# A change to a kernel

A Trainium2 kernel in raw Bass. Each change is traced through the code before it is run; then its result is given, and at the end why.

## The inputs

From the reference program:

~~~python
D_MODEL = 1024
BATCH = 1
SEQ = 256
DEPTH = 2
HEAD_DIM = 64
N_MIXERS = 2
DSW_GROUPS = ((128, 1), (512, 4), (2048, 16))
DSW_N_GROUPS = len(DSW_GROUPS)
DSW_HEADS_PER_GROUP = D_MODEL // (2 * HEAD_DIM)
DSW_HEADS = DSW_N_GROUPS * DSW_HEADS_PER_GROUP
DSW_OUT_WIDTH = DSW_HEADS_PER_GROUP * HEAD_DIM
MOBA_HEADS = D_MODEL // HEAD_DIM
MOBA_BLOCK = 256
MOBA_TOPK = 3
MOBA_Q_CHUNK = 32
D_FF = 4 * D_MODEL
REL_BUCKETS = 32
REL_MAX_DISTANCE = 2048
BIAS_HEADS = max(DSW_HEADS, MOBA_HEADS)
N_A_LAYERS = (DEPTH + 1) // 2
N_B_LAYERS = DEPTH // 2
EPS = 1e-6
NEG = -1e30
SCALE = HEAD_DIM ** -0.5
CTX_LEN = 256
GRID_W = 64
ROPE_THETA = 10000.0
QBLK = 128
A_HEADS = (D_MODEL // 2) // HEAD_DIM
A_KV_HEADS = A_HEADS // 4
A_WIDTH = A_HEADS * HEAD_DIM
B_WIDTH = D_MODEL - A_WIDTH
CONV_WIDTH = 31
AB_IN = A_WIDTH + 2 * A_KV_HEADS * HEAD_DIM + 2 * B_WIDTH
C_HEADS = (D_MODEL // 2) // HEAD_DIM
C_KV_HEADS = C_HEADS // 4
C_WIDTH = C_HEADS * HEAD_DIM
WINDOW = 128
def setup_inputs(seed=0):
    out = dict(first_inputs(seed))
    for name, value in second_inputs(seed + 1).items():
        if name != "x":
            out[name + "_2"] = value
    return out
def setup_inputs(seed=0):
    import zlib
    import numpy as np
    out = dict(_drawn_inputs(seed))
    spreads = {}
    factors = {'norm_mix': 4.647,
     'norm_ffn': 3.232,
     'a_q_gain': 8.0,
     'a_k_gain': 8.0,
     'b_q_gain': 8.0,
     'b_k_gain': 8.0,
     'ctx_2': 3.723,
     'mod_b_2': 2.802,
     'ln1_g_2': 8.0,
     'ln2_g_2': 5.759,
     'q_norm_a_2': 8.0,
     'k_norm_a_2': 8.0,
     'conv_b_2': 8.0,
     'conv_ln_g_2': 8.0,
     'conv_ln_b_2': 8.0,
     'q_norm_c_2': 8.0,
     'k_norm_c_2': 22.826,
     'sink_c_2': 8.0,
     'pool_scale_2': 8.0,
     'rt_grp_b_2': 8.0,
     'rt_exp_b_2': 8.0}
    for name, (base, spread) in spreads.items():
        noise = np.random.default_rng([zlib.crc32(name.encode()), seed]).standard_normal(out[name].shape)
        drawn = base * np.exp(spread * noise) if base else spread * noise
        out[name] = jnp.asarray(drawn.astype(out[name].dtype))
    for name, factor in factors.items():
        out[name] = (out[name] * factor).astype(out[name].dtype)
    return out
~~~

## The kernel

This version passes the check below. Parts that the changes do not touch are left out, as marked.

~~~python
from contextlib import ExitStack
import numpy as np
import concourse.bass as bass
from concourse import mybir
def Record(**fields):
    return type("Record", (), fields)
F32, I32, U32 = mybir.dt.float32, mybir.dt.int32, mybir.dt.uint32
ALU, ACT, AX = mybir.AluOpType, mybir.ActivationFunctionType, mybir.AxisListType.X
P = 128
D = 1024
KD = D // P
SEQ = CTX = 256
HD = 64
SCALE = HD ** -0.5
EPS = 1e-6
NEG = -1e30
BANK = 512
# ... lines 18 to 20 left out
A_HEADS, B_HEADS = NG * GH, 16
BUCKETS, MAX_DIST = 32, 2048
TOEP = 384
D_FF = 4 * D
FF_TILES = D_FF // BANK
MOD_N = 6 * D // BANK
TAPS = 31
# ... lines 28 to 34 left out
MOD_STEPS = 2 * KD - 1
# ... lines 36 to 57 left out
    parts["slot"] = np.tile(np.arange(CAP), (P, 1))
# ... lines 59 to 61 left out
    parts["first"] = np.tile(EG - np.arange(EG), (P, 1))
    parts["full"] = np.tile(CAP * np.arange(1, FULL + 1), (P, 1))
# ... lines 64 to 69 left out
    col = 0
# ... lines 71 to 74 left out
    table = np.concatenate([np.asarray(a, np.float32).reshape(P, -1) for a in parts.values()], 1)
# ... lines 76 to 83 left out
    diag = np.zeros((BUCKETS, 3 * TOEP), np.float32)
# ... lines 85 to 113 left out
VROWS = _row
N_VLOADS = len(VEC) + 8
N_VACT = 8
# ... lines 117 to 120 left out
        self.used, self.next = [0] * RING, 0
    def tiles(self, n, trips=1):
# ... lines 123 to 133 left out
    def __init__(self, eng, sem, start=0):
        self.eng, self.sem, self.n = eng, sem, start
# ... lines 136 to 138 left out
    def wait(self):
        self.eng.wait_ge(self.sem, self.n)
def build(nc, ins, out):
    ctx = ExitStack()
    with ctx:
# ... lines 144 to 146 left out
        def sem(name):
            return ctx.enter_context(nc.semaphore(name))
# ... lines 149 to 151 left out
        def shared(kind, **totals):
            if kind not in kinds:
                kinds[kind] = (sems(kind, " ".join(totals)), {n: 0 for n in totals})
            sem_set, base = kinds[kind]
            before = Record(**base)
            for n, total in totals.items():
                base[n] += total
            return sem_set, before
# ... lines 160 to 162 left out
        hx = sb("hx", [P, 2, D])
        xn = sb("xn", [P, 2, D])
# ... lines 165 to 169 left out
        convw = sb("convw", [P, 4, TAPS])
# ... lines 171 to 173 left out
        small = sb("small", [P, 144])
# ... lines 175 to 177 left out
        PS = ctx.enter_context(nc.psum_tensor("PS", [P, 8, BANK], F32))
        def C(name):
            a, b = CONST[name]
            return const[:, a:b]
        ident = C("ident")
# ... lines 183 to 192 left out
        XL = area(0, KD, SEQ)
        def vcol(name, i=0, n=1):
            return vec[:, VEC[name] + i:VEC[name] + i + n]
        def w8(tile, n=BANK):
            return ring[:, tile.slot, 0:KD * n].rearrange("p (k n) -> p k n", k=KD)
# ... lines 198 to 204 left out
        R = Ring()
        T_aqkv = R.tiles(9)
        T_awo = R.tiles(1)
        T_ffn = [None, None]
# ... lines 209 to 229 left out
        full = [sem(f"tile_full{s}") for s in range(RING)]
        used = [sem(f"tile_used{s}") for s in range(RING)]
        def use(tile, i=0):
            return i * tile.per + tile.first
        def tile_full(eng, tile, i=0):
# ... lines 235 to 253 stand in the diff
            for s, v in events:
                eng.wait_ge(s, v)
        def pe_norm(pe, n):
            for t in range(2):
                pe.wait_ge(n.s.norm, n.b.norm + t + 1)
                for k in range(KD):
                    col = (k % 2) * SEQ + t * P
# ... lines 261 to 271 stand in the diff
            for s, v in n.ready:
                act.wait_ge(s, v)
# ... lines 274 to 280 left out
        def act_norm(act, n, table_ready=()):
            act_norm_sums(act, n)
            at(act, *table_ready)
            norm_out(act, n, 0)
# ... lines 285 to 293 left out
        def dve_norm(dve, n, between=None):
            dve_norm_rows(dve, n)
            if between:
                between()
            norm_out(dve, n, 1)
        def norm_out(eng, n, half):
            for k in range(4 * half, 4 * half + 4):
                if k % 2 == 0:
                    eng.wait_ge(n.s.turned, n.b.turned + k // 2 + 1)
                src, dst = PS[:, n.bank + k // 2, (k % 2) * SEQ:(k % 2 + 1) * SEQ], n.dst[:, k, :]
# ... lines 304 to 323 stand in the diff
                unit.last = not hold and (u == len(units) - 1 or units[u + 1].tile is not unit.tile)
                if unit.last:
                    unit.done = (used[unit.tile.slot], unit.tile.first + 1)
                else:
                    products += 1
                    unit.done = (s.product, b.product + products)
                unit.free = []
                if unit.qk:
                    unit.n, n_qk = n_qk, n_qk + 1
                    unit.free.append((s.norm, b.norm + n_qk))
                if unit.v is not None:
                    n_v += 1
                    unit.free.append((s.value, b.value + n_v))
            q.qks = [u for u in units if u.qk]
            q.done = [(s.out, b.out + n_qk), (s.value, b.value + n_v)]
            return q
        def unit(tile, t, width=BANK, qk=None, v=None, v_src=0):
# ... lines 341 to 357 stand in the diff
            if between:
                between()
            if waiting:
                pe_turn_heads(pe, q, waiting)
        def pe_turn_heads(pe, q, w):
# ... lines 363 to 368 left out
            mm.then_inc(q.s.turned, 1)
        def act_qkv(act, q):
            waiting = []
            for u, w in enumerate(q.units):
# ... lines 373 to 379 stand in the diff
                        act.wait_ge(q.s.sum, q.b.sum + w.n - 1)
# ... lines 381 to 387 stand in the diff
                    waiting.append(w)
            if waiting:
                act_heads_out(act, q, waiting.pop())
        def act_heads_out(act, q, w):
            act.wait_ge(q.s.turned, q.b.turned + w.n + 1)
# ... lines 393 to 397 left out
        def stat(i, n):
            return small[:, 16 + (i * 2 + n % 2) * 8:24 + (i * 2 + n % 2) * 8]
        def dve_qkv(dve, q, between=None):
            own = own_steps(dve)
            for u, w in enumerate(q.units):
# ... lines 403 to 418 left out
                if w.qk.rope is None:
                    for c in range(w.qk.dup):
                        ins = dve.tensor_tensor(dst[:, :, c, :], src, inv, ALU.mult)
# ... lines 422 to 436 left out
                for c in range(w.qk.dup):
                    ins = dve.tensor_tensor(dst[:, :, c, :], r[1], r[2], ALU.add)
# ... lines 439 to 441 left out
        def paired_attention(steps, ready, probs, turned, turned_bank, score_bank, score_bufs, out_bank, biased=True,
                             sinks=None):
# ... lines 444 to 459 left out
        def pe_pairs(pe, a, between=None):
# ... lines 461 to 507 left out
        def act_pairs(act, a, between=None):
# ... lines 509 to 537 left out
        def dve_pairs(dve, a, between=None):
# ... lines 539 to 581 left out
        def proj_stage(src, units, ready, temp=None, bank=lambda u: u % 8):
# ... lines 583 to 594 left out
        def pe_proj(pe, x, first=0):
            at(pe, *x.ready)
            for u, w in enumerate(x.units):
                if u < first:
                    continue
                tile_full(pe, w.tile)
                if u >= 8:
                    pe.wait_ge(x.s.added, x.b.added + u - 7)
                for i, (k, rhs) in enumerate(w.terms):
                    mm = pe.matmul(PS[:, x.bank(u), :], x.src(k)[:, w.t * P:(w.t + 1) * P], rhs,
                                   start=(i == 0), stop=(i == len(w.terms) - 1))
                mm.then_inc(w.done[0], 1)
        def pe_proj_part(pe, x, u, first, last):
            w = x.units[u]
            tile_full(pe, w.tile)
            for i in range(first, last):
                k, rhs = w.terms[i]
                mm = pe.matmul(PS[:, x.bank(u), :], x.src(k)[:, w.t * P:(w.t + 1) * P], rhs,
                               start=(i == 0), stop=(i == len(w.terms) - 1))
            if last == len(w.terms):
                mm.then_inc(w.done[0], 1)
        def dve_proj(dve, x, units=None):
            for u, w in enumerate(x.units):
                if units is not None and u not in units:
                    continue
                gated = x.temp[:, u % 2, :]
                at(dve, w.done)
                src = PS[:, x.bank(u), :]
                if w.gate is not None:
                    dve.tensor_tensor(gated, src, w.gate, ALU.mult).then_inc(x.s.gated, 1)
# ... lines 625 to 641 stand in the diff
                    if not isinstance(j, int) or j:
                        pe.wait_ge(s.relu, b0.relu + 2 * j - 1 + b)
                    for c in (2 * b, 2 * b + 1):
                        for k in range(KD):
# ... lines 646 to 652 stand in the diff
                for t in range(2):
                    for h in range(2):
                        for c in range(4):
# ... lines 656 to 661 stand in the diff
                for tile in tiles:
                    tile_used(pe, tile, i)
                for g in range(4):
                    mm = pe.matmul(PS[32 * g:32 * g + 32, 2 + half, :], ones[:, 0:32], macc[half][:, g, :],
# ... lines 666 to 673 stand in the diff
            for j in range(1, FF_TILES - 3):
# ... lines 675 to 696 left out
        def act_ffn(act, f, tail=None):
            s, b0 = f.s, f.b
            for j in range(FF_TILES):
                if tail and j == FF_TILES - 1:
                    act.wait_ge(s.mod_sum, b0.mod_sum + MOD_N // 2)
                    tail()
                tile, i = ffn_tile(f.t, j)
                for b in range(2):
# ... lines 705 to 715 stand in the diff
                    dve.wait_ge(s.relu, b0.relu + 2 * j + b + 1)
                    dve.tensor_tensor(hiddenT[:, j % 2, 2 * b:2 * b + 2, :].rearrange("p a b -> p (a b)"),
                                      relu[:, b, :], relu[:, b, :], ALU.mult).then_inc(s.hidden, 1)
            def mod_part(r, b, tile, i, ks):
                base = b0.mod_step + (2 * r + b) * MOD_STEPS
                for k in ks:
                    for v in range(2):
# ... lines 723 to 725 left out
                        else:
                            dve.wait_ge(s.mod_step, base + n - 1)
                            ins = dve.scalar_tensor_tensor(acc, w, silu_c[:, k, v:v + 1], acc, ALU.mult, ALU.add)
# ... lines 729 to 749 left out
            if rows:
                rows()
# ... lines 752 to 762 stand in the diff
                if r:
                    pool.wait_ge(s.mod_row, b0.mod_row + r)
                for b in range(2):
                    cols = slice((2 * r + b) * BANK, (2 * r + b + 1) * BANK)
                    pool.dma_start(modbias[64 * b:64 * b + 64, :],
                                   ins["mod_b_2"][f.l:f.l + 1, cols].to_broadcast([64, BANK])).then_inc(s.mod_bias, 16)
                pool.wait_ge(s.mod_row, b0.mod_row + r + 1)
                for b in range(2):
                    cols = slice((2 * r + b) * BANK, (2 * r + b + 1) * BANK)
                    pool.dma_start(mod_d[f.l, :, cols], modrow[64 * b:64 * b + 64:32, :]).then_inc(s.mod_out, 16)
# ... lines 773 to 779 stand in the diff
            for t in range(2):
# ... lines 781 to 787 stand in the diff
                for t in range(2):
                    scores, values, keys = [], [[], []], P * (t + 1)
                    for g in range(groups):
                        c = g * GH // 2 + p
                        for u in range(2):
                            half = slice(u * HD, (u + 1) * HD)
                            scores.append((u, g * keys, qkT[half, c, t * P:(t + 1) * P], qkT[half, k_pair0 + c, 0:keys]))
                            values[u] += [v[:, kt, (2 * c + u) * HD:(2 * c + u + 1) * HD] for kt in range(t + 1)]
                    steps.append(Record(scores=scores, values=values, width=groups * keys,
                                         bias=[bias_of(p, u)[:, :, SEQ - keys:SEQ] for u in range(2)],
# ... lines 798 to 806 left out
        at_a = paired_attention(
            paired_steps(GH // 2, NG, 12, v_a, lambda p, u: bias_bufs_a[p % 3][:, u],
                         lambda p: [(s_bias[p % 3], 32 * (p // 3 + 1))], ot_a),
            q_a.done, lambda i, u: area(W0 + 1536 * (i % 2) + 768 * u, 768)[:, 0:NG * P * (i % 2 + 1)],
            [area(W0 + 3072, wide)], lambda j: 4, lambda i, u: 2 * u, 1, 7)
# ... lines 812 to 822 stand in the diff
            for t in range(2):
# ... lines 824 to 830 stand in the diff
                         lambda p, u: bias_bufs_b[p // 4][:, 2 * (p % 4) + u:2 * (p % 4) + u + 1],
# ... lines 832 to 835 left out
        pr_b = proj_stage(lambda k: ot_b[:, k, :], [
# ... lines 837 to 844 stand in the diff
                for k in range(KD):
# ... lines 846 to 1074 left out
        def dve_moe(dve, m, first=None, after=None):
# ... lines 1076 to 1095 left out
            do(dve.tensor_tensor(m.gmark, m.gmark, over(C("first"), shape, 1), ALU.mult))
# ... lines 1097 to 1119 left out
            dve.tensor_tensor(m.slot_hot, over(C("slot"), [P, n, CAP], 1), over(pos, [P, n, CAP], 2),
                              ALU.is_equal).then_inc(s.placed, 1)
# ... lines 1122 to 1131 left out
                row_done(dve.tensor_scalar(m.row[:, first:last], PS[:, 7, first:last], -2.0, C("half"),
                                           ALU.mult, ALU.add))
# ... lines 1134 to 1147 left out
                do(dve.tensor_tensor(marks, over(pos, [P, n, full], 2), over(C("full")[:, 0:full], [P, n, full], 1),
                                     ALU.is_ge))
# ... lines 1150 to 1159 left out
                dve.tensor_tensor(m.slot_hot, over(C("slot"), [P, n, CAP], 1), over(slot, [P, n, CAP], 2),
                                  ALU.is_equal).then_inc(s.placed, 1)
# ... lines 1162 to 1326 left out
        s_mod = sems("mod", "rows turned copied gain")
# ... lines 1328 to 1347 left out
        def grouped_steps(tiles, out, keys_of, bias_of=None):
# ... lines 1349 to 1375 left out
        s_conv = sems("conv", "w_rows w_turned w_ready taps diagonal product evicted part pooled mean centred squared var root inverse scaled out")
# ... lines 1377 to 1382 left out
        L.at = second_attention(grouped_steps(4, ot_ab, lambda t: (0, 512) if t < 2 else (SEQ, SEQ + CTX)),
                                L.qc.done + L.q.done + glu_done, 6, biased=False)
# ... lines 1385 to 1389 left out
        L.pr = proj_stage(lambda k: ot_ab[:, k, :] if k < 4 else MT[:, k, :], out_units(T_abo, (2, 3), (0, 1)),
                          L.at.done, temp=area(12288, 2, BANK))
# ... lines 1392 to 1399 left out
        units = attention_units(T_cd[0], T_cd[1], (0, 1), (0, 1, 2, 3), "q_norm_c_2", "k_norm_c_2")
# ... lines 1401 to 1411 left out
        L.at = second_attention(
            grouped_steps(2, MT1, lambda t: (0, 512), lambda t: band[:, t:t + 1, :]),
            L.q.done + [(s_band.loaded, 16), (s_nsinks, 1)], 7,
            sinks=lambda p, u, sign: sinks[:, (1 - sign) // 2, 2 * p:2 * p + 2][:, u if isinstance(u, slice) else slice(u, u + 1)])
        L.pr = proj_stage(lambda k: MT1[:, k, :], out_units(T_cdo, (0, 1)), L.at.done + [(s_pool.out, 4)])
# ... lines 1417 to 1494 left out
        convrows = modacc[0:TAPS, 1, :]
        s_out = sem("out_stored")
        vrows = arena[0:VROWS, 11264:11264 + P]
        table = arena[0:BUCKETS, 11400:11400 + A_HEADS]
        diag = arena[0:BUCKETS, 16000:16000 + 3 * TOEP]
# ... lines 1500 to 1514 left out
        s_vrows_pool = sem("vec_rows_loaded_by_pool")
# ... lines 1516 to 1534 left out
        def _(sp):
            def load(tile, src, i=0):
                assert tile.first or isinstance(i, int)
                if tile.first:
                    sp.wait_ge(used[tile.slot], use(tile, i))
                kk, n = src.shape[1], src.shape[2]
                sp.dma_start(ring[:, tile.slot, 0:kk * n].rearrange("p (k n) -> p k n", k=kk), src)\
                    .then_inc(full[tile.slot], 16)
            def columns(w, n, width=BANK):
                c = slice(n, n + width) if isinstance(n, int) else bass.ds(n, width)
                return w[:, c].rearrange("(k p) n -> p k n", p=P)
            def ffn_loads(l, T):
# ... lines 1547 to 1560 left out
                load(T.tail[4], columns(w1, (FF_TILES - 1) * BANK))
                load(T.tail[5], rows(FF_TILES - 2))
# ... lines 1563 to 1569 stand in the diff
            load(T_awo[0], ins["a_w_o"][0].rearrange("(k p) n -> p k n", p=P))
            ffn_loads(0, T_ffn[0])
# ... lines 1572 to 1631 left out
            for n, t in enumerate(combine_order(2)):
                sp.wait_ge(moes[1].s.combined, moes[1].b.combined + n + 1)
                sp.dma_start(out[0][t * P:(t + 1) * P, :], hx[:, t, :]).then_inc(s_out, 16)
            sp.wait_ge(s_out, 32)
# ... lines 1636 to 1669 stand in the diff
                if slot >= 6 and slot % 4 == 2 and p < KD:
# ... lines 1671 to 1679 stand in the diff
            at(pe, *mod_ready, (s_conv.w_ready, 1))
# ... lines 1681 to 1775 left out
        def _(act):
            vector_loads(act, s_vfirst, slice(0, 1))
            vector_loads(act, s_vrows, slice(1, N_VACT))
            act.dma_start(diag, ins["shape_diag"]).then_inc(s_diag, 16)
            act.dma_start(table, ins["rel_bias"]).then_inc(s_diag, 16)
# ... lines 1781 to 1800 stand in the diff
            act_ffn(act, f_b, tail=ctx_sums)
# ... lines 1802 to 1885 left out
        def _(dve):
            dve.memset(silu_c[:, :, :], 0.0).then_inc(s_set, 1)
            dve.memset(ones, 1.0).then_inc(s_set, 1)
            def vectors():
# ... lines 1890 to 1896 stand in the diff
            for brow, rows, part in ((browA, A_HEADS, 1), (browB, B_HEADS, 2)):
                dve.scalar_tensor_tensor(brow, PS[0:rows, 7, 0:TOEP], 1 / SCALE,
                                         diag[0:rows, part * TOEP:(part + 1) * TOEP], ALU.mult, ALU.add)\
# ... lines 1900 to 1908 stand in the diff
                dve.wait_ge(s_mod.copied, l + 1)
                for j in range(2):
                    for which in range(2):
                        sc = l * 96 + j * 48 + 24 * which + 8
# ... lines 1913 to 1927 stand in the diff
                for v in range(2):
                    gain = rope_gain[:, v, :]
                    tab = rope_tab[:, v, 0, :].rearrange("p (t d) -> p t d", t=2)
                    dve.tensor_tensor(tab, rope_src[:, 0, :].rearrange("p (t d) -> p t d", t=2),
                                      gain.unsqueeze(1).to_broadcast([P, 2, HD]), ALU.mult).then_inc(L.s.rope_ready, 1)
# ... lines 1933 to 2025 left out
        def _(pool):
# ... lines 2027 to 2037 left out
            def bias_load_b(half):
# ... lines 2039 to 2045 stand in the diff
            bias_load_a(2)
            pool.wait_ge(at_a.s.top, at_a.b.top + 4)
            bias_load_a(3)
            bias_store(browB, bias_b)
            pool_ffn(pool, f_a)
# ... lines 2051 to 2061 stand in the diff
            L0, L1 = second
            def rope_loads(L, q_name, k_name):
# ... lines 2064 to 2100 left out
def kernel(**inputs):
# ... lines 2102 to 2104 left out
    table, diag, rope, window, band = shape_constants()
    arrays = {name: np.ascontiguousarray(a) for name, a in inputs.items()}
    arrays.update(shape_table=table, shape_diag=diag, shape_rope=rope, shape_window=window, shape_pool=band)
    ins = {name: nc.dram_tensor(name, a.shape, mybir.dt.from_np(a.dtype), kind="ExternalInput").ap()
# ... lines 2109 to 2112 left out
~~~

## The check

Each version is built for the chip and then run in the instruction-level simulator with its race detector on. The run must end, and the outputs must be finite and agree with the reference within bounds. A version can fail by a data race, a semaphore race, a deadlock, NaN or inf, wrong values, a read of memory that it has not written, or a refusal by the build. The simulator fills memory that was never written with NaN and refuses most reads of bytes that still belong to an earlier tile.

## Change 1, to the kernel above

~~~diff
--- before.py
+++ after.py
@@ -235,19 +235,28 @@
             eng.wait_ge(full[tile.slot], (use(tile, i) + 1) * 16)
         def tile_used(eng, tile, i=0):
             eng.wait_ge(used[tile.slot], use(tile, i) + 1)
-        s_const, s_x = sem("const_loaded"), sem("x_loaded")
+        s_const, s_x, s_half = sem("const_loaded"), sem("x_loaded"), sem("first_weight_half_loaded")
         s_set = sem("silu_zeroed_ones_set")
         s_own = sem("vector_own_step")
         s_vrows, s_vT, s_vec, s_silu = sem("vec_rows_loaded"), sem("vec_transposed"), sem("vec_ready"), sem("silu_ready")
         s_diag, s_brow, s_bsb, s_bd = sem("diag_loaded"), sem("bias_rows"), sem("bias_rows_ready"), sem("bias_stored")
         def norm_stage(src, dst, gain, shift, ready, bank=0, col=0, spare=None):
-            s, b = shared("norm", squares=2, root=2, norm=2, turned=4, out=8)
+            s, b = shared("norm", squares=2, root=2, norm=2, turned=4, out_act=4, out_dve=4)
             return Record(src=src, dst=dst, gain=gain, shift=shift, ready=ready, s=s, b=b, bank=bank,
                            squares=[xn[:, t] if spare is None else spare for t in range(2)],
                            total=small[:, col:col + 2], root=small[:, col + 4:col + 6],
                            inverse=small[:, col + 6:col + 8],
-                           turned=(s.turned, b.turned + 4), done=[(s.out, b.out + 8)],
+                           turned=(s.turned, b.turned + 4),
+                           done=[(s.out_act, b.out_act + 4), (s.out_dve, b.out_dve + 4)],
                            read=[(s.norm, b.norm + 2), (s.squares, b.squares + 2)])
+        def raw_norm_stage(src, gain, added, order, banks, col):
+            s, b = shared("norm", squares=2, root=1, norm=1, turned=4, out_act=2, out_dve=2)
+            return Record(src=src, gain=gain, added=added, order=order, banks=banks, s=s, b=b,
+                          total=small[:, col:col + 2], eps2=small[:, col + 2:col + 4], root=small[:, col + 4:col + 6],
+                          inverse=small[:, col + 6:col + 8],
+                          first=[(s.out_dve, b.out_dve + 1), (s.out_act, b.out_act + 1)],
+                          done=[(s.out_dve, b.out_dve + 2), (s.out_act, b.out_act + 2)],
+                          squared=[(s.squares, b.squares + 2)])
         def own_steps(dve):
             return counts.setdefault("own", Count(dve, s_own))
         def at(eng, *events):
@@ -261,11 +270,52 @@
                     mm = pe.transpose(PS[:, n.bank + k // 2, col:col + P], xn[:, t, k * P:(k + 1) * P], ident)
                     if t == 1 and k % 2:
                         mm.then_inc(n.s.turned, 1)
+        def pe_raw_turn(pe, n, i):
+            t, h = n.order[i]
+            at(pe, *n.added(t, h))
+            for k in range(4):
+                mm = pe.transpose(PS[:, n.banks[i], k * P:(k + 1) * P],
+                                  n.src[:, t, (4 * h + k) * P:(4 * h + k + 1) * P], ident)
+            mm.then_inc(n.s.turned, 1)
+        def act_raw_out(act, n, i):
+            t, h = n.order[i]
+            act.wait_ge(n.s.turned, n.b.turned + i + 1)
+            for k in range(4):
+                out = act.activation(XL[:, 4 * h + k, t * P:(t + 1) * P], PS[:, n.banks[i], k * P:(k + 1) * P],
+                                     ACT.Copy, scale=n.gain[:, 4 * h + k:4 * h + k + 1])
+            out.then_inc(n.s.out_act, 1)
+        def dve_raw_out(dve, n, i):
+            t, h = n.order[i]
+            dve.wait_ge(n.s.turned, n.b.turned + i + 1)
+            dve.tensor_tensor(XL[:, 4 * h:4 * h + 4, t * P:(t + 1) * P],
+                              PS[:, n.banks[i], :].rearrange("p (k t) -> p k t", k=4),
+                              n.gain[:, 4 * h:4 * h + 4].unsqueeze(2).to_broadcast([P, 4, P]), ALU.mult)\
+               .then_inc(n.s.out_dve, 1)
+        def act_raw_square(act, n, t):
+            for h in range(2):
+                at(act, *n.added(t, h))
+            act.activation(xn[:, t], n.src[:, t], ACT.Square, accum_out=n.total[:, t:t + 1]).then_inc(n.s.squares, 1)
+        def act_raw_root(act, n):
+            act.wait_ge(n.s.squares, n.b.squares + 2)
+            root(act, n.root, n.total, D).then_inc(n.s.root, 1)
+        def dve_raw_scales(dve, n):
+            dve.wait_ge(n.s.root, n.b.root + 1)
+            own = own_steps(dve)
+            own(dve.tensor_scalar(n.eps2, n.total, EPS / D, EPS * EPS, ALU.mult, ALU.add))
+            dve.reciprocal(n.inverse, n.root).then_inc(n.s.norm, 1)
+            own.wait()
+        def dve_raw_square_inverse(dve, n):
+            dve.wait_ge(n.s.squares, n.b.squares + 2)
+            own = own_steps(dve)
+            own(dve.tensor_scalar(n.eps2, n.total, 1.0 / D, EPS, ALU.mult, ALU.add))
+            own.wait()
+            own(dve.reciprocal(n.inverse, n.eps2))
+            own.wait()
         def pe_awake(pe, bank, n):
             for _ in range(n):
                 pe.matmul(PS[:, bank, :], ones, const[:, 0:BANK], start=True, stop=True)
-        def root(act, dst, total, n):
-            return act.activation(dst, total, ACT.Sqrt, bias=C("eps"), scale=1.0 / n)
+        def root(act, dst, total, n, eps=None):
+            return act.activation(dst, total, ACT.Sqrt, bias=C("eps") if eps is None else eps, scale=1.0 / n)
         def act_root_table(act):
             act.activation(small[:, 15:16], C("eps"), ACT.Sqrt)
         def act_norm_sums(act, n, tiles=(0, 1)):
@@ -304,20 +354,20 @@
                 g, b = n.gain[:, k:k + 1], None if n.shift is None else n.shift[:, k:k + 1]
                 if half == 0:
                     if b is None:
-                        eng.activation(dst, src, ACT.Copy, scale=g).then_inc(n.s.out, 1)
+                        eng.activation(dst, src, ACT.Copy, scale=g).then_inc(n.s.out_act, 1)
                     else:
-                        eng.activation(dst, src, ACT.Identity, scale=g, bias=b).then_inc(n.s.out, 1)
+                        eng.activation(dst, src, ACT.Identity, scale=g, bias=b).then_inc(n.s.out_act, 1)
                 elif b is None:
-                    eng.tensor_scalar(dst, src, g, None, ALU.mult).then_inc(n.s.out, 1)
+                    eng.tensor_scalar(dst, src, g, None, ALU.mult).then_inc(n.s.out_dve, 1)
                 else:
-                    eng.tensor_scalar(dst, src, g, b, ALU.mult, ALU.add).then_inc(n.s.out, 1)
-        def qkv_stage(src, units, normed, squares, rotated=None, hold=False):
+                    eng.tensor_scalar(dst, src, g, b, ALU.mult, ALU.add).then_inc(n.s.out_dve, 1)
+        def qkv_stage(src, units, normed, squares, rotated=None, hold=False, raw=None, halves=None):
             n = sum(bool(w.qk) for w in units)
             released = 0 if hold else len({id(w.tile) for w in units})
             s, b = shared("heads", product=len(units) - released, square=n, sum=n,
                           root=n, norm=n, turned=n, out=n, value=sum(w.v is not None for w in units))
             q = Record(src=src, units=units, normed=normed, squares=squares, rotated=rotated,
-                        s=s, b=b)
+                        s=s, b=b, raw=raw, halves=halves)
             products = n_qk = n_v = 0
             for u, unit in enumerate(units):
                 unit.first = u == 0 or units[u - 1].tile is not unit.tile
@@ -341,17 +391,29 @@
             return Record(tile=tile, t=t, width=width, qk=qk, v=v, v_src=v_src)
         def heads(n, dst, gain=None, rope=None, dup=1):
             return Record(n=n, dst=dst, gain=gain, rope=rope, dup=dup, pairs=n * dup // 2)
-        def pe_qkv(pe, q, between=None):
+        def pe_qkv(pe, q, between=None, behind=None):
             waiting = None
             for u, w in enumerate(q.units):
-                if w.first:
+                split = u == 0 and q.halves is not None
+                if split:
+                    at(pe, q.halves)
+                elif w.first:
                     tile_full(pe, w.tile)
                 if u >= 4:
                     at(pe, *q.units[u - 4].free)
+                if q.raw is not None and u < 2:
+                    at(pe, *(q.raw.done if u else q.raw.first))
                 for k in range(KD):
+                    if k == KD // 2 and u == 0 and q.raw is not None:
+                        pe_raw_turn(pe, q.raw, 2)
+                        pe_raw_turn(pe, q.raw, 3)
+                        if split:
+                            tile_full(pe, w.tile)
                     mm = pe.matmul(PS[:, u % 4, 0:w.width], q.src[:, k, w.t * P:(w.t + 1) * P],
                                    w8(w.tile, w.width)[:, k, :], start=(k == 0), stop=(k == KD - 1))
                 mm.then_inc(w.done[0], 1)
+                if behind and u == 0:
+                    behind()
                 if waiting:
                     pe_turn_heads(pe, q, waiting)
                 waiting = w if w.qk else None
@@ -373,7 +435,11 @@
                 at(act, w.done)
                 if w.v is not None:
                     n = w.width - w.v_src
-                    act.copy(w.v, PS[:, u % 4, w.v_src:w.v_src + n]).then_inc(q.s.value, 1)
+                    src = PS[:, u % 4, w.v_src:w.v_src + n]
+                    if q.raw is None:
+                        act.copy(w.v, src).then_inc(q.s.value, 1)
+                    else:
+                        act.activation(w.v, src, ACT.Copy, scale=q.raw.inverse[:, w.t:w.t + 1]).then_inc(q.s.value, 1)
                 if w.qk:
                     n = w.qk.n * HD
                     if w.n >= 2:
@@ -381,7 +447,10 @@
                     act.activation(q.squares[:, w.n % 2, 0:n], PS[:, u % 4, 0:n], ACT.Square)\
                        .then_inc(q.s.square, 1)
                     act.wait_ge(q.s.sum, q.b.sum + w.n + 1)
-                    root(act, stat(2, w.n)[:, 0:w.qk.n], stat(0, w.n)[:, 0:w.qk.n], HD).then_inc(q.s.root, 1)
+                    if q.raw is not None and w.n == 0:
+                        act.wait_ge(q.raw.s.norm, q.raw.b.norm + 1)
+                    root(act, stat(2, w.n)[:, 0:w.qk.n], stat(0, w.n)[:, 0:w.qk.n], HD,
+                         None if q.raw is None else q.raw.eps2[:, w.t:w.t + 1]).then_inc(q.s.root, 1)
                 if waiting:
                     act_heads_out(act, q, waiting.pop())
                 if w.qk:
@@ -625,17 +694,34 @@
                     dve.wait_ge(x.s.gated, x.b.gated + u + 1)
                     src = gated
                 dve.tensor_tensor(w.res, w.res, src, ALU.add).then_inc(x.s.added, 1)
-        def ffn_stage(l, tiles, ready):
+        def ffn_stage(l, tiles, raw):
             two, pairs = 2 * FF_TILES, MOD_N // 2
-            s, b = shared("mlp", w1=FF_TILES, relu=two, hidden=two, added=4, mod_step=2 * pairs * MOD_STEPS,
+            s, b = shared("mlp", product=FF_TILES + 3, relu=two, hidden=two, added=4, mod_step=2 * pairs * MOD_STEPS,
                           mod_sum=pairs, mod_row=pairs, mod_bias=32 * pairs, mod_out=32 * pairs)
-            return Record(l=l, t=tiles, ready=ready, s=s, b=b, done=[(s.added, b.added + 4)],
+            return Record(l=l, t=tiles, raw=raw, s=s, b=b, done=[(s.added, b.added + 4)],
                            mod_stored=[(s.mod_out, b.mod_out + 32 * pairs)])
         hiddenT = area(5120, 2, 4, 2 * P)
         relu = area(4096, 2, BANK)
         macc = (modacc[:, :, :], xn[:, :, :].rearrange("p a (b c) -> p (a b) c", c=BANK))
-        def pe_ffn(pe, f, tail=None):
+        def pe_ffn(pe, f, tail=None, rows_turned=None):
             s, b0 = f.s, f.b
+            def w1_first(tile):
+                def part(c, ks):
+                    for k in ks:
+                        mm = pe.matmul(PS[:, c // 2, (c % 2) * 2 * P:(c % 2 + 1) * 2 * P],
+                                       w8(tile)[:, k, c * P:(c + 1) * P], XL[:, k, :],
+                                       start=(k == 0), stop=(k == KD - 1))
+                    return mm
+                tile_full(pe, tile)
+                at(pe, *f.raw.first)
+                part(0, range(KD // 2))
+                part(2, range(KD // 2))
+                pe_raw_turn(pe, f.raw, 3)
+                at(pe, *f.raw.done)
+                part(0, range(KD // 2, KD))
+                part(1, range(KD)).then_inc(s.product, 1)
+                part(2, range(KD // 2, KD))
+                part(3, range(KD)).then_inc(used[tile.slot], 1)
             def w1(tile, j, i=0):
                 tile_full(pe, tile, i)
                 for b in range(2):
@@ -646,7 +732,7 @@
                             mm = pe.matmul(PS[:, b, (c % 2) * 2 * P:(c % 2 + 1) * 2 * P],
                                            w8(tile)[:, k, c * P:(c + 1) * P], XL[:, k, :],
                                            start=(k == 0), stop=(k == KD - 1))
-                    mm.then_inc(used[tile.slot] if b else s.w1, 1)
+                    mm.then_inc(used[tile.slot] if b else s.product, 1)
             def w2(tile, j, half, i=0, first=False, last=False):
                 tile_full(pe, tile, i)
                 pe.wait_ge(s.hidden, b0.hidden + 2 * (j + 1))
@@ -656,6 +742,10 @@
                             mm = pe.matmul(PS[:, 4 + 2 * t + h, :], hiddenT[:, half, c, t * P:(t + 1) * P],
                                            w4(tile)[:, c, h * BANK:(h + 1) * BANK],
                                            start=first and c == 0, stop=last and c == 3)
+                        if last and (t, h) != (1, 1):
+                            mm.then_inc(s.product, 1)
+                        if last and rows_turned and (t, h) == (1, 0):
+                            rows_turned()
                 mm.then_inc(used[tile.slot], 1)
             def mod_sums(r, half, tiles, i):
                 pe.wait_ge(s.mod_step, b0.mod_step + 2 * MOD_STEPS * (r + 1))
@@ -666,8 +756,7 @@
                                    start=True, stop=True)
                 mm.then_inc(s.mod_sum, 1)
             T = f.t
-            at(pe, *f.ready)
-            w1(T.head[0], 0)
+            w1_first(T.head[0])
             w1(T.head[1], 1)
             w2(T.head[4], 0, 0, first=True)
             mod_sums(0, 0, T.head[2:4], 0)
@@ -705,11 +794,11 @@
                     if b:
                         tile_used(act, tile, i)
                     else:
-                        act.wait_ge(s.w1, b0.w1 + j + 1)
+                        act.wait_ge(s.product, b0.product + j + 1)
                     if j:
                         act.wait_ge(s.hidden, b0.hidden + 2 * j - 1 + b)
                     act.activation(relu[:, b, :], PS[:, b, :], ACT.Relu).then_inc(s.relu, 1)
-        def dve_ffn(dve, f, rows=None, tail=None):
+        def dve_ffn(dve, f, rows=None, tail=None, before_last=None):
             s, b0 = f.s, f.b
             def hidden_out(j):
                 for b in range(2):
@@ -752,11 +841,18 @@
             hidden_out(FF_TILES - 1)
             if tail:
                 tail()
-            tile_used(dve, f.t.tail[6])
+            dve_raw_square_inverse(dve, f.raw)
             for t in range(2):
                 for h in range(2):
+                    if (t, h) == (1, 1):
+                        if before_last:
+                            before_last()
+                        tile_used(dve, f.t.tail[6])
+                    else:
+                        dve.wait_ge(s.product, b0.product + FF_TILES + 2 * t + h + 1)
                     r = hx[:, t, h * BANK:(h + 1) * BANK]
-                    dve.tensor_tensor(r, r, PS[:, 4 + 2 * t + h, :], ALU.add).then_inc(s.added, 1)
+                    dve.scalar_tensor_tensor(r, PS[:, 4 + 2 * t + h, :], f.raw.inverse[:, t:t + 1], r,
+                                             ALU.mult, ALU.add).then_inc(s.added, 1)
         def pool_ffn(pool, f):
             s, b0 = f.s, f.b
             for r in range(MOD_N // 2):
@@ -773,7 +869,8 @@
         QK0, W0 = 2048, 12288
         qkT = area(QK0, 24, SEQ)
         qkv_bufs = dict(normed=area(W0, 3, BANK), squares=area(W0 + 1536, 2, BANK))
-        n_a1 = norm_stage(hx, XL, vcol("norm_mix", 0, 8), None, [(s_x, 16)])
+        BY_TOKENS, BY_HALVES = ((0, 0), (0, 1), (1, 0), (1, 1)), ((0, 0), (1, 0), (0, 1), (1, 1))
+        n_a1 = raw_norm_stage(hx, vcol("norm_mix", 0, 8), lambda t, h: [(s_x, 16)], BY_TOKENS, (0, 1, 2, 3), 0)
         v_a = area(8192, 2, A_HEADS * HD)
         units = []
         for n in range(9):
@@ -781,7 +878,7 @@
                 dst = qkT[:, 4 * n:4 * n + 4, t * P:(t + 1) * P] if n < 6 else None
                 units.append(unit(T_aqkv[n], t, qk=heads(8, dst, vcol("a_q_gain" if n < 3 else "a_k_gain")) if n < 6
                                   else None, v=v_a[:, t, (n - 6) * BANK:(n - 5) * BANK] if n >= 6 else None))
-        q_a = qkv_stage(XL, units, **qkv_bufs)
+        q_a = qkv_stage(XL, units, raw=n_a1, halves=(s_half, 16), **qkv_bufs)
         def paired_steps(pairs, groups, k_pair0, v, bias_of, ready_of, out):
             steps = []
             for p in range(pairs):
@@ -812,11 +909,13 @@
         at_a.turned_free = lambda j, bank: at_a.copies_to[j - 1] + min(bank + 1, at_a.copies[j - 1]) if j else 0
         pr_a = proj_stage(lambda k: ot_a[:, k, :], [
             Record(tile=T_awo[0], t=t, terms=[(k, w4(T_awo[0])[:, k, h * BANK:(h + 1) * BANK]) for k in range(4)],
-                    res=hx[:, t, h * BANK:(h + 1) * BANK], gate=None) for t in range(2) for h in range(2)],
+                    res=hx[:, t, h * BANK:(h + 1) * BANK], gate=None) for h in range(2) for t in range(2)],
             at_a.done)
-        n_a2 = norm_stage(hx, XL, vcol("norm_ffn", 0, 8), None, pr_a.done)
-        f_a = ffn_stage(0, T_ffn[0], n_a2.done)
-        n_b1 = norm_stage(hx, XL, vcol("norm_mix", 8, 8), None, f_a.done)
+        n_a2 = raw_norm_stage(hx, vcol("norm_ffn", 0, 8), lambda t, h: [(pr_a.s.added, pr_a.b.added + 2 * h + t + 1)],
+                              BY_HALVES, (4, 5, 6, 7), 8)
+        f_a = ffn_stage(0, T_ffn[0], n_a2)
+        n_b1 = raw_norm_stage(hx, vcol("norm_mix", 8, 8), lambda t, h: [(f_a.s.added, f_a.b.added + 2 * t + h + 1)],
+                              BY_TOKENS, (0, 1, 2, 3), 0)
         v_b = area(6144, 2, D)
         units = []
         for n in range(6):
@@ -824,7 +923,7 @@
                 dst = qkT[:, 4 * n:4 * n + 4, t * P:(t + 1) * P] if n < 4 else None
                 units.append(unit(T_bqkv[n], t, qk=heads(8, dst, vcol("b_q_gain" if n < 2 else "b_k_gain")) if n < 4
                                   else None, v=v_b[:, t, (n - 4) * BANK:(n - 3) * BANK] if n >= 4 else None))
-        q_b = qkv_stage(XL, units, **qkv_bufs)
+        q_b = qkv_stage(XL, units, raw=n_b1, **qkv_bufs)
         ot_b = area(8192, 8, SEQ)
         at_b = paired_attention(
             paired_steps(B_HEADS // 2, 1, 8, v_b,
@@ -837,8 +936,9 @@
             Record(tile=T_bwo[h], t=t, terms=[(k, w8(T_bwo[h])[:, k, :]) for k in range(8)],
                     res=hx[:, t, h * BANK:(h + 1) * BANK], gate=None) for h in range(2) for t in range(2)],
             at_b.done, bank=lambda u: u if u else 6)
-        n_b2 = norm_stage(hx, XL, vcol("norm_ffn", 8, 8), None, pr_b.done)
-        f_b = ffn_stage(1, T_ffn[1], n_b2.done)
+        n_b2 = raw_norm_stage(hx, vcol("norm_ffn", 8, 8), lambda t, h: [(pr_b.s.added, pr_b.b.added + 2 * h + t + 1)],
+                              BY_HALVES, (4, 5, 6, 7), 8)
+        f_b = ffn_stage(1, T_ffn[1], n_b2)
         def pe_logits(pe, m, tiles):
             pe.wait_ge(m.s.weights, m.b.weights + 64)
             for t in tiles:
@@ -1563,7 +1663,10 @@
                 load(T.tail[6], rows(FF_TILES - 1))
             sp.dma_start(hx[:, :, :], ins["x"][0].rearrange("(t p) d -> p t d", p=P)).then_inc(s_x, 16)
             sp.dma_start(const[:, :], ins["shape_table"]).then_inc(s_const, 16)
-            load(T_aqkv[0], columns(ins["a_w_qkv"][0], 0))
+            first = columns(ins["a_w_qkv"][0], 0)
+            for half, landed in ((0, s_half), (1, full[T_aqkv[0].slot])):
+                ks = slice(half * KD // 2, (half + 1) * KD // 2)
+                sp.dma_start(w8(T_aqkv[0])[:, ks, :], first[:, ks, :]).then_inc(landed, 16)
             sp.wait_ge(s_diag, 32)
             for n in range(1, 9):
                 load(T_aqkv[n], columns(ins["a_w_qkv"][0], n * BANK))
@@ -1636,34 +1739,46 @@
         @block.tensor
         def _(pe):
             pe.wait_ge(s_const, 16)
-            pe_norm(pe, n_a1)
             pe.wait_ge(s_vfirst, 16)
             pe.transpose(PS[:, 5, 0:FIRST], vrows[0:FIRST], ident[0:FIRST, 0:FIRST]).then_inc(s_vT, 1)
-            pe.wait_ge(s_vrows, 16 * (N_VACT - 1))
-            pe.wait_ge(s_vrows_pool, 16 * (N_VLOADS - N_VACT))
-            pe.transpose(PS[:, 4, 0:VROWS], vrows, ident[0:VROWS, 0:VROWS]).then_inc(s_vT, 1)
-            pe.wait_ge(s_diag, 32)
-            pe.matmul(PS[0:A_HEADS, 7, 0:TOEP], table, diag[:, 0:TOEP], start=True, stop=True).then_inc(s_brow, 1)
-            at(pe, *n_a1.done)
-            pe_qkv(pe, q_a)
+            pe_raw_turn(pe, n_a1, 0)
+            pe_raw_turn(pe, n_a1, 1)
+            def vectors_and_bias_rows():
+                pe.wait_ge(s_vrows, 16 * (N_VACT - 1))
+                pe.wait_ge(s_vrows_pool, 16 * (N_VLOADS - N_VACT))
+                pe.transpose(PS[:, 4, 0:VROWS], vrows, ident[0:VROWS, 0:VROWS]).then_inc(s_vT, 1)
+                pe.wait_ge(s_diag, 32)
+                pe.matmul(PS[0:A_HEADS, 7, 0:TOEP], table, diag[:, 0:TOEP], start=True, stop=True)\
+                  .then_inc(s_brow, 1)
+                pe.wait_ge(s_vec, 2)
+                pe.wait_ge(s_bsb, 2)
+            pe_qkv(pe, q_a, behind=vectors_and_bias_rows)
             pe_pairs(pe, at_a)
-            pe_proj(pe, pr_a)
-            pe_awake(pe, 5, 3)
-            pe_norm(pe, n_a2)
+            def proj_into_ffn(pr, n, first):
+                at(pe, *pr.ready)
+                for u in range(first, 3):
+                    pe_proj_part(pe, pr, u, 0, len(pr.units[u].terms))
+                pe_raw_turn(pe, n, 0)
+                pe_raw_turn(pe, n, 1)
+                pe_proj_part(pe, pr, 3, 0, len(pr.units[3].terms))
+                pe_raw_turn(pe, n, 2)
+            proj_into_ffn(pr_a, n_a2, 0)
             pe.wait_ge(s_silu, 2)
-            pe_ffn(pe, f_a)
             def turn_mod(l, bank):
                 pe.wait_ge(s_mod.rows, 16 * (l + 1))
                 pe.transpose(PS[:, bank, 0:96], modrows[0:96, l, :], ident[0:96, 0:96]).then_inc(s_mod.turned, 1)
-            pe_awake(pe, 0, 4)
-            pe_norm(pe, n_b1)
-            turn_mod(0, 6)
-            pe.wait_ge(s_conv.w_rows, 16)
-            for c in range(4):
-                mm = pe.transpose(PS[:, 7, c * TAPS:(c + 1) * TAPS], convrows[:, c * P:(c + 1) * P],
-                                  ident[0:TAPS, 0:TAPS])
-            mm.then_inc(s_conv.w_turned, 1)
-            at(pe, *n_b1.done)
+            def turn_first_mod():
+                turn_mod(0, 2)
+                pe.wait_ge(s_conv.w_rows, 16)
+                for c in range(4):
+                    mm = pe.transpose(PS[:, 3, c * TAPS:(c + 1) * TAPS], convrows[:, c * P:(c + 1) * P],
+                                      ident[0:TAPS, 0:TAPS])
+                mm.then_inc(s_conv.w_turned, 1)
+            def turn_rows():
+                pe_raw_turn(pe, n_b1, 0)
+                pe_raw_turn(pe, n_b1, 1)
+            pe_ffn(pe, f_a, tail=turn_first_mod, rows_turned=turn_rows)
+            at(pe, (s_mod.copied, 1), (s_conv.w_ready, 1))
             pe_qkv(pe, q_b)
             def first_unit(slot):
                 p = (slot - 6) // 4
@@ -1671,9 +1786,7 @@
                     pe.wait_ge(at_b.s.out, at_b.b.out + 2 * p + 1)
                     pe_proj_part(pe, pr_b, 0, p, p + 1)
             pe_pairs(pe, at_b, between=first_unit)
-            pe_proj(pe, pr_b, first=1)
-            pe_awake(pe, 5, 3)
-            pe_norm(pe, n_b2)
+            proj_into_ffn(pr_b, n_b2, 1)
             L0, L1 = second
             def ctx_norm():
                 pe_norm(pe, L0.nc)
@@ -1781,20 +1894,31 @@
             act.wait_ge(s_set, 1)
             act.activation(small[:, 15:16], silu_c[:, 0, 0:1], ACT.Sqrt)
             act.wait_ge(s_const, 16)
-            act_norm(act, n_a1, table_ready=[(s_vec, 1)])
+            def raw_rows(n):
+                act_raw_square(act, n, 0)
+                act_raw_out(act, n, 1)
+                act_raw_square(act, n, 1)
+                act_raw_root(act, n)
+                act_raw_out(act, n, 3)
+            act.wait_ge(s_vec, 1)
+            raw_rows(n_a1)
             act.wait_ge(s_vec, 2)
             for j, name in enumerate(("c_2", "c_ctx_2")):
                 act.activation(silu_c[:, :, j], vcol(name, 0, KD), ACT.Silu).then_inc(s_silu, 1)
             act_qkv(act, q_a)
             act_pairs(act, at_a)
+            def raw_halves(n):
+                act_raw_out(act, n, 1)
+                act_raw_out(act, n, 2)
+                for t in range(2):
+                    act_raw_square(act, n, t)
+            raw_halves(n_a2)
+            act_ffn(act, f_a)
             act_root_table(act)
-            act_norm(act, n_a2)
-            act_ffn(act, f_a)
-            act_norm(act, n_b1)
+            raw_rows(n_b1)
             act_qkv(act, q_b)
             act_pairs(act, at_b)
-            act_root_table(act)
-            act_norm(act, n_b2)
+            raw_halves(n_b2)
             L0, L1 = second
             def ctx_sums():
                 act_norm_sums(act, L0.nc)
@@ -1890,7 +2014,10 @@
                 dve.wait_ge(s_vT, 1)
                 dve.tensor_copy(vec[:, 0:FIRST], PS[:, 5, 0:FIRST]).then_inc(s_vec, 1)
                 dve.wait_ge(s_vec, 1)
-            dve_norm(dve, n_a1, between=vectors)
+            vectors()
+            dve_raw_out(dve, n_a1, 0)
+            dve_raw_out(dve, n_a1, 2)
+            dve_raw_scales(dve, n_a1)
             dve.wait_ge(s_vT, 2)
             dve.tensor_copy(vec[:, FIRST:], PS[:, 4, FIRST:VROWS]).then_inc(s_vec, 1)
             dve.wait_ge(s_brow, 1)
@@ -1900,9 +2027,12 @@
                    .then_inc(s_bsb, 1)
             dve_qkv(dve, q_a)
             dve_pairs(dve, at_a)
-            dve_proj(dve, pr_a)
-            dve_norm(dve, n_a2)
-            dve_ffn(dve, f_a)
+            def proj_into_ffn(pr, n):
+                dve_proj(dve, pr, (0, 1, 2))
+                dve_raw_out(dve, n, 0)
+                dve_proj(dve, pr, (3,))
+                dve_raw_out(dve, n, 3)
+            proj_into_ffn(pr_a, n_a2)
             def modulation(l, bank):
                 dve.wait_ge(s_mod.turned, l + 1)
                 dve.tensor_copy(modT[:, l * 96:(l + 1) * 96], PS[:, bank, 0:96]).then_inc(s_mod.copied, 1)
@@ -1913,15 +2043,17 @@
                         dve.scalar_tensor_tensor(gain_of(l, j, which), modT[:, sc:sc + KD], 1.0,
                                                  vcol(("ln1_g_2", "ln2_g_2")[which], l * KD, KD), ALU.add, ALU.mult)\
                            .then_inc(s_mod.gain, 1)
-            dve_norm(dve, n_b1)
-            modulation(0, 6)
-            dve.wait_ge(s_conv.w_turned, 1)
-            dve.tensor_copy(convw[:, :, :], PS[:, 7, 0:4 * TAPS].rearrange("p (c k) -> p c k", c=4))\
-               .then_inc(s_conv.w_ready, 1)
+            def first_modulation():
+                modulation(0, 2)
+                dve.wait_ge(s_conv.w_turned, 1)
+                dve.tensor_copy(convw[:, :, :], PS[:, 3, 0:4 * TAPS].rearrange("p (c k) -> p c k", c=4))\
+                   .then_inc(s_conv.w_ready, 1)
+            dve_ffn(dve, f_a, tail=first_modulation, before_last=lambda: dve_raw_out(dve, n_b1, 0))
+            dve_raw_out(dve, n_b1, 2)
+            dve_raw_scales(dve, n_b1)
             dve_qkv(dve, q_b)
             dve_pairs(dve, at_b)
-            dve_proj(dve, pr_b)
-            dve_norm(dve, n_b2)
+            proj_into_ffn(pr_b, n_b2)
             L0, L1 = second
             def rope_tables(L):
                 dve.wait_ge(L.s.rope_loaded, L.b.rope_loaded + 48)
@@ -2039,7 +2171,7 @@
                 pool.dma_start(bias_bufs_b[half], bias_b[8 * half:8 * half + 8].rearrange("h p k -> p h k"))\
                     .then_inc(s_bias[half], 16)
             pool.wait_ge(s_bd, 16)
-            at(pool, *n_a1.done)
+            at(pool, *n_a1.squared)
             bias_load_a(0)
             bias_load_a(1)
             at(pool, *q_a.done)
@@ -2051,11 +2183,11 @@
             def mod_rows(l):
                 pool.dma_start(modrows[0:96, l, :], mod_d[l].rearrange("j (r c) -> (j r) c", c=P))\
                     .then_inc(s_mod.rows, 16)
-            at(pool, *f_a.mod_stored, *f_a.done)
+            at(pool, *f_a.mod_stored)
             mod_rows(0)
             pool.dma_start(convrows, ins["conv_w_2"][0]).then_inc(s_conv.w_rows, 16)
             pool.wait_ge(s_bd, 32)
-            at(pool, *n_b1.done)
+            at(pool, *n_b1.squared)
             bias_load_b(0)
             at(pool, *q_b.done)
             bias_load_b(1)
~~~

### Trace

1. The hunks in order.
- Semaphores: `s_half` is added. `norm_stage` splits `out` into `out_act`/`out_dve`. `raw_norm_stage` takes `small[:, col:col+8]` as total, eps2, root and inverse.
- Helpers: raw turn, out, square, root, scales and square-inverse are added. `root` gains an `eps` operand.
- `pe_qkv`/`act_qkv`: halves, raw turns 2 and 3 into `banks[2]`, `banks[3]`, a `behind` hook, and scaled v copies.
- FFN: `s.w1` becomes `s.product` (FF_TILES+3). `w1_first`, `rows_turned`, `before_last` and a scaled residual add are added.
- Stages: `n_a1`/`n_b1` use banks 0-3 and col 0. `n_a2`/`n_b2` use banks 4-7 and col 8. `pr_a` units are reordered.
- SP: the first weight tile loads in two halves.
- Engine programs: PE, ACT and DVE are reordered. The pool waits on `squared` instead of `done`, and `*f_a.done` is dropped.

2. Shared counters. Can raw and plain norm stages disagree on names? Both pass squares, root, norm, turned, out_act, out_dve. Raw totals are 2,1,1,4,2,2, and its increments are two squares, one root, one norm (the reciprocal), four turns, and two outs per engine. In `norm_out` each engine handles four k, matching 4 and 4. The counts agree.

3. Split first tile. The first half increments `s_half` by 16 and the second increments `full[slot]` by 16. PE waits 16 on `s_half` before k=0, then calls `tile_full` at k=4. Each semaphore has a single DMA behind its wait, so no partial sum can satisfy it.

4. q_a on PE. Turn 0 goes to bank 0 and turn 1 to bank 1. Unit 0 waits `raw.first`: DVE out 0 = (0,0) and ACT out 1 = (0,1). XL for t=0 is then complete for all k, and bank 0 has been read. At k=4, turns 2 and 3 fill banks 2 and 3 while bank 0's group stays open. `first_mm` clears bits only in its own bank, so that group survives. Unit 1 waits `raw.done`, which covers bank 1 and t=1. Units 2 and 3 reuse banks 2 and 3 after their readers.

5. Does `behind` deadlock? PE transposes into bank 4, multiplies into bank 7, then waits `s_vec` 2 and `s_bsb` 2. DVE first needs turns 0 and 2 (issued in unit 0) and the root. ACT's root needs its own squares and out 1. DVE then waits `s_vT` 2 and `s_brow`, both issued before PE's waits. There is no cycle.

6. Scaling in q_a. The head sums lack the 1/rms factor; `eps2 = total*EPS/D + EPS*EPS` = EPS*(ms+EPS), the matching epsilon. The v copy uses `inverse`. ACT waits `raw.s.norm` before its first eps2 read. That increment sits on the reciprocal, issued after the eps2 write; VectorE is a strict FIFO queue with a drain between held ops, and the page gives no completion rule stronger than that for this pair. This stays a smaller doubt.

7. `proj_into_ffn`. Units run h-major, so unit u=2h+t, and `added` 2h+t+1 matches. Turns 0 to 2 write banks 4 to 6. For pr_b, unit 0 sits in bank 6, and turn 2 = (0,1) waits added 3, after unit 0's add. Turn 3 in bank 7 waits added 4. DVE does units 0-2, out 0, unit 3, out 3. PE issues turn 0 before unit 3, so DVE's out 0 can proceed.

8. `w1_first`. `first` covers (0,0) and (1,0), that is k 0-3 for both tokens. `part(0, 0..3)` opens bank 0 and `part(2, 0..3)` opens bank 1. After `raw.done`, part 0 finishes before part 1 starts in bank 0, and part 2 before part 3 in bank 1. No start clears an unfinished neighbour. Banks 0 and 1 were freed by added 1 and 2.

9. Product counts with FF_TILES=8. First-half increments give 1..8. The last w2 adds 9, 10, 11 for (0,0), (0,1), (1,0). DVE waits 8+2t+h+1 = 9, 10, 11, then `used` for (1,1). `rows_turned` after (1,0) waits added 1 and 2, which DVE supplies before `before_last`. No cycle shows. Banks 0 and 1 were last read by relu 7, ordered through `hidden`.

10. Tail banks. `turn_mod(0, 2)` and the conv transposes in bank 3 wait for `mod_rows`, behind `mod_stored`, so the mod rows in banks 2 and 3 were already read. The later n_b1 turns 2 and 3 wait `(s_mod.copied, 1), (s_conv.w_ready, 1)`. Where PE calls `tail` is left out, as are the addresses of `modrows` and the bias buffers.

11. FFN scaling. relu squared is homogeneous of degree 2, so the factor is 1/(ms+EPS), which `dve_raw_square_inverse` computes with `own.wait()` between its ops. The `scalar_tensor_tensor` has one PSUM tensor, one SBUF tensor and a [P,1] scalar, which is legal.

12. The columns of `small`. For n_a2, col=8: total 8:10, eps2 10:12, root 12:14, `inverse` = `small[:, 14:16]`. `stat` begins at 16, so it is clear. What else uses 8..15? `act_root_table` is `act.activation(small[:, 15:16], C("eps"), ACT.Sqrt)`. Column 15 is `inverse` for t=1.

13. When does that write run? The new ACT order is `act_ffn(act, f_a)`, `act_root_table(act)`, `raw_rows(n_b1)`. ACT's last wait before it belongs to relu j=7, b=1. DVE runs `hidden_out(7)`, the tail, then writes `n.inverse` (14:16), and reads `inverse[:, 1:2]` in the (1,0) and (1,1) adds. DVE's relu wait covers relu 7 but not the following table write. Its `squares` wait refers to ACT instructions before `act_ffn`. `s_mod.turned` comes from PE, which has at most relu 7 behind it. ACT does not wait for the adds until after the table write. Could a later ACT increment order it? Its next is `squares` of n_b1, which DVE meets only through `root`, in `dve_raw_scales`, after all four adds. So ACT's write of column 15 is unordered with both DVE's write and its reads of it.

14. Old layout: `inverse` was `small[:, 6:8]` at the default col 0, so for those stages column 15 was scratch. The start-up Sqrt into the same column precedes n_a2's use through many waits and is harmless. In f_b no printed root-table call follows the relus; the fault is f_a's.

15. Weighing. By likely timing the ACT write lands first and values come out right; if late, t=1 would be scaled by sqrt(EPS). The simulator's race detector needs no bad timing, only the missing order. Deadlock and bank conflicts closed in the printed lines. The forecast is a data race on `small[:, 15:16]` between ACT's table warm-up and DVE's `inverse` during the first FFN's end.

Verdict before the run: it fails with a data race (chance of passing: 5 in 100).

### Result

The version failed with a data race.

~~~text
RaceCondition: Single-core race (core 0)
WRITE(small) without proper synchronization with prior op WRITE(small) which is Activation instruction #129, but this WRITE is only synchronized with Activation instructions through #128.
Prior Instruction I-5688 : ACT Activation out=[dt.float32@small_set+15:[[144, 128], [1, 1]]] in=[dt.float32@const_set+899:[[902, 128], [1, 1]], 0, 1, 0] func=ActivationFunctionType.Sqrt 
Current Instruction I-7507 : DVE Reciprocal wait:S[vector_own_step]>=22 out=[dt.float32@small_set+14:[[144, 128], [1, 2]]] in=[dt.float32@small_set+10:[[144, 128], [1, 2]]]  update:S[vector_own_step]++1
~~~

## Trying a fix

Steps 12 and 13 found it: the prior ACT Sqrt I-5688 writes `small+15`, and the DVE Reciprocal I-7507 writes `small+14`, two columns, synchronized only through Activation #128, one short of #129. The warm-up can take a column outside every stage; a new column 144 serves every call of `act_root_table`.

~~~diff
--- before.py
+++ after.py
@@ -172,5 +172,5 @@
         modrow = sb("modrow", [P, BANK])
         modbias = sb("modbias", [P, BANK])
-        small = sb("small", [P, 144])
+        small = sb("small", [P, 145])
         modT = sb("modT", [P, 2 * 96])
         modg = sb("modg", [P, 8 * KD])
@@ -318,5 +318,5 @@
             return act.activation(dst, total, ACT.Sqrt, bias=C("eps") if eps is None else eps, scale=1.0 / n)
         def act_root_table(act):
-            act.activation(small[:, 15:16], C("eps"), ACT.Sqrt)
+            act.activation(small[:, 144:145], C("eps"), ACT.Sqrt)
         def act_norm_sums(act, n, tiles=(0, 1)):
             for s, v in n.ready:
@@ -1893,5 +1893,5 @@
             act.dma_start(table, ins["rel_bias"]).then_inc(s_diag, 16)
             act.wait_ge(s_set, 1)
-            act.activation(small[:, 15:16], silu_c[:, 0, 0:1], ACT.Sqrt)
+            act.activation(small[:, 144:145], silu_c[:, 0, 0:1], ACT.Sqrt)
             act.wait_ge(s_const, 16)
             def raw_rows(n):
~~~

`small` was 144 columns wide before, so column 144 belongs to no printed stage, and only ACT writes it. The early warm-up keeps its place in ACT's program and writes column 144 too. The wider tensor needs a few more bytes per partition, which could exceed a tight total. A second fault may be hidden: `ctx_sums` runs inside `act_ffn` for `f_b`, and its columns, left out, could overlap `n_b2` at 8 to 15. The first risk is small, the second real. Chance of passing: 66 in 100.

The patched version deadlocked.

~~~text
DeadlockException: Deadlock detected!
simulate(): machine quiescent with 42 timeline(s) still parked — deadlock:
  core 0 I-141: parked on SemWait { wait: SyncWait { sync_type: semaphore, id: 109, ant_name: Some("tile_used3"), wait_mode: sem_ge_imm, wait_value: Some(7), wait_reg: None }, receive_overhead_ns: 0 }
  core 0 I-2132: parked on DeviceAcquire { device: Engine { engine: PE, component: WAIT_STAGE }, role: OTHER, parts: DeviceParts { mask: 65535, mode: 0 } }
  core 0 I-2132: parked on SemWait { wait: SyncWait { sync_type: semaphore, id: 135, ant_name: Some("heads_norm"), wait_mode: sem_ge_imm, wait_value: Some(13), wait_reg: None }, receive_overhead_ns: 29 }
  core 0 I-2133: parked on DeviceAcquire { device: Engine { engine: PE, component: WAIT_STAGE }, role: OTHER, parts: DeviceParts { mask: 65535, mode: 0 } }
[cut]
~~~

### A second try, on top of the first

The first race is gone; a fault it hid now shows. PE waits for `heads_norm` 13, the first head of `q_b` after the 12 of `q_a`, so DVE never reached it. Every `raw_norm_stage` reserves `root=1, norm=1`, but `n_a2` and `n_b2` use only `dve_raw_square_inverse`, which raises neither. `n_b1` therefore starts at root 2, and `dve_raw_scales` waits for 3, while `n_a1` and `n_b1` together give 2. DVE stops there. Step 2 credited each raw stage with increments that only two make. A repair must reserve them only where `act_raw_root` runs; a flag does it, and keeps `n_b2` from shifting the later plain stages. As a precaution against the `ctx_sums` overlap, likely but unprinted, `n_b2` also gets its own columns 145 to 152. The message is cut after PE.

~~~diff
--- before.py
+++ after.py
@@ -172,5 +172,5 @@
         modrow = sb("modrow", [P, BANK])
         modbias = sb("modbias", [P, BANK])
-        small = sb("small", [P, 145])
+        small = sb("small", [P, 153])
         modT = sb("modT", [P, 2 * 96])
         modg = sb("modg", [P, 8 * KD])
@@ -250,6 +250,6 @@
                            done=[(s.out_act, b.out_act + 4), (s.out_dve, b.out_dve + 4)],
                            read=[(s.norm, b.norm + 2), (s.squares, b.squares + 2)])
-        def raw_norm_stage(src, gain, added, order, banks, col):
-            s, b = shared("norm", squares=2, root=1, norm=1, turned=4, out_act=2, out_dve=2)
+        def raw_norm_stage(src, gain, added, order, banks, col, rooted=1):
+            s, b = shared("norm", squares=2, root=rooted, norm=rooted, turned=4, out_act=2, out_dve=2)
             return Record(src=src, gain=gain, added=added, order=order, banks=banks, s=s, b=b,
                           total=small[:, col:col + 2], eps2=small[:, col + 2:col + 4], root=small[:, col + 4:col + 6],
@@ -913,5 +913,5 @@
             at_a.done)
         n_a2 = raw_norm_stage(hx, vcol("norm_ffn", 0, 8), lambda t, h: [(pr_a.s.added, pr_a.b.added + 2 * h + t + 1)],
-                              BY_HALVES, (4, 5, 6, 7), 8)
+                              BY_HALVES, (4, 5, 6, 7), 8, rooted=0)
         f_a = ffn_stage(0, T_ffn[0], n_a2)
         n_b1 = raw_norm_stage(hx, vcol("norm_mix", 8, 8), lambda t, h: [(f_a.s.added, f_a.b.added + 2 * t + h + 1)],
@@ -938,5 +938,5 @@
             at_b.done, bank=lambda u: u if u else 6)
         n_b2 = raw_norm_stage(hx, vcol("norm_ffn", 8, 8), lambda t, h: [(pr_b.s.added, pr_b.b.added + 2 * h + t + 1)],
-                              BY_HALVES, (4, 5, 6, 7), 8)
+                              BY_HALVES, (4, 5, 6, 7), 145, rooted=0)
         f_b = ffn_stage(1, T_ffn[1], n_b2)
         def pe_logits(pe, m, tiles):
~~~

Root and norm bases become 0 for `n_a1`, 1 for `n_b1` and 2 after it, equal to the increments made, so both the DVE wait and the ACT wait in `act_qkv` are met. Squares, turns and outs already balance in all four stages. The wider `small` takes 36 bytes per partition more than at first, which the build may refuse. The second half of the kernel, mostly left out, has not been reached yet and may hide another race. Chance of passing: 77 in 100.

The patched version passed the check.

The pass bears out the count repair; the patched version was not run on a chip. The patch cures both faults, adds no order and gives up 36 bytes per partition. The first fault could also be removed by placing `inverse` of `n_a2` in its `root` columns, 12:14, which no printed line uses for that stage. The second try's "must reserve them only where `act_raw_root` runs" is too strict: raising `root` and `norm` once in `n_a2` and `n_b2` would balance the counts too. Moving `n_b2` to column 145 rests on a guess at left-out lines, and no run tested that move, or the start-up Sqrt's new column, alone.

## Why change 1 failed

The message itself gives the rule: a write must be ordered after the other engine's earlier write to the same bytes. Before the change the four printed plain norms kept `inverse` in 6:8, and for them the warm-up's column was scratch.

For shared totals the rule is that a stage reserves just as many increments as it raises, wherever a later stage waits from the base that results. The old plain stages all ran the same steps, so their bases held.

A chip can be harmed by the race: the Trainium skill's architecture page says engines run in parallel and synchronize only through semaphores. A table write that lands between the reciprocal and the adds would scale the FFN output of token tile 1 by sqrt(eps) (not run).

The trace in hindsight. The forecast was right, and steps 12 and 13 decided it with the reported pair. Step 2 is false: "Raw totals are 2,1,1,4,2,2, and its increments are two squares, one root, one norm" holds only for `n_a1` and `n_b1`. The run after the first patch showed the resulting hang, and the deadlock half of step 15's "Deadlock and bank conflicts closed" falls with it. Step 8's "Banks 0 and 1 were freed by added 1 and 2" fits only `f_a`: `pr_b` puts unit 0 in bank 6, so in `f_b` bank 0 was last used by earlier work whose lines are partly left out. Step 13's "which DVE meets only through `root`" is too strong: `dve_raw_out(dve, n_b1, 2)` waits for a PE turn that comes after PE's wait on ACT's `out_act`, and ACT raises that after its first square. This too comes after all four adds, so the conclusion of step 13 stands. Step 10 rested partly on left-out lines. Step 6's eps2 doubt overlooks a second order. `dve_raw_scales` ends with `own.wait()`, which covers the eps2 write, before `dve_qkv` starts, and ACT waits for `q.s.sum` before it reads `eps2`. That closes the doubt if `dve_qkv` raises `sum`, in lines that are left out.

To carry over. When a stage record moves to new scratch columns, list every other writer of those columns, table warm-ups included. When stages share counter totals, recount the increments of each instance, not of the helper set.
